# A change to a kernel

A Trainium2 kernel in raw Bass. Each change is traced through the code before it is run; then its result is given, and at the end why.

## The inputs

From the reference program:

~~~python
D_MODEL = 1024
BATCH = 1
SEQ = 1024
DEPTH = 2
N_META = 16
D_MIX = 1024
FOURIER_HEADS = 4
FOURIER_HEAD_DIM = 64
D_FOURIER = FOURIER_HEADS * FOURIER_HEAD_DIM
POOL_WINDOWS = (2, 4, 8, 16)
N_POOL_GROUPS = 4
POOL_GROUP_DIM = 64
D_POOL = N_POOL_GROUPS * POOL_GROUP_DIM
MLA_HEADS = 4
QK_NOPE_DIM = 128
QK_ROPE_DIM = 64
V_HEAD_DIM = 128
D_ATTN = MLA_HEADS * V_HEAD_DIM
Q_LORA_RANK = 384
KV_LORA_RANK = 256
ROPE_THETA = 10000.0
QUERY_BLOCK = 128
NORM_EPS = 1e-6
IN_SIZES = (D_FOURIER, D_FOURIER, D_POOL, D_POOL, Q_LORA_RANK, KV_LORA_RANK, QK_ROPE_DIM, D_ATTN)
D_IN = 2 * D_FOURIER + 2 * D_POOL + Q_LORA_RANK + KV_LORA_RANK + QK_ROPE_DIM + D_ATTN
DEPTH_2 = 1
PLE_DIM = 256
N_BRANCHES = 4
BRANCH_WIDTH = D_MODEL // 4
HEAD_DIM = 64
N_HEADS = BRANCH_WIDTH // HEAD_DIM
S5_GROUP_CH = 16
S5_GROUPS = BRANCH_WIDTH // S5_GROUP_CH
S5_STATE = 64
RWKV_DECAY_LORA = 64
RWKV_AAA_LORA = 64
RWKV_GATE_LORA = 128
D_FF = 4 * D_MODEL
QBLOCK = 128
LN_EPS = 1e-5
def setup_inputs(seed=0):
    out = dict(first_inputs(seed))
    for name, value in second_inputs(seed + 1).items():
        if name != "x":
            out[name + "_2"] = value
    return out
def setup_inputs(seed=0):
    import zlib
    import numpy as np
    out = dict(_drawn_inputs(seed))
    spreads = {}
    factors = {'q_norm_w': 3.501, 'kv_norm_w': 2.747}
    for name, (base, spread) in spreads.items():
        noise = np.random.default_rng([zlib.crc32(name.encode()), seed]).standard_normal(out[name].shape)
        drawn = base * np.exp(spread * noise) if base else spread * noise
        out[name] = __import__('jax').numpy.asarray(drawn.astype(out[name].dtype))
    for name, factor in factors.items():
        out[name] = (out[name] * factor).astype(out[name].dtype)
    return out
~~~

## The kernel

This version passes the check below. Parts that the changes do not touch are left out, as marked.

~~~python
from contextlib import ExitStack, contextmanager
from functools import partial
import math
import numpy as np
import concourse.bass as bass
from concourse import mybir
F32 = mybir.dt.float32
I32 = mybir.dt.int32
FR = mybir.dt.float32r
ACT = mybir.ActivationFunctionType
ALU = mybir.AluOpType
AX = mybir.AxisListType.X
# ... lines 13 to 38 left out
class Core:
# ... lines 40 to 56 left out
    def place(self, name, shape, at, dt=F32):
        base = -(-self.nc.sbuf_base // 32) * 32
        with self.scope():
            if at > base:
                self.tensors += 1
                self.ctx.enter_context(self.nc.sbuf_tensor(f"fill_{self.tensors}", [P, (at - base) // 4], F32))
            assert -(-self.nc.sbuf_base // 32) * 32 == at
# ... lines 64 to 113 left out
        self.core, self.tiles, self.taken = core, tiles, 0
# ... lines 115 to 214 left out
        self.core, self.g, self.acc, self.hi, self.lo, self.nch, self.ch = core, g, acc, hi, lo, nch, ch
# ... lines 216 to 242 left out
class ScaledProducts:
    AHEAD = 4
    def __init__(self, core, n, hi, lo, src, scale, nch, ch, r, r_cols, rows, sq, follows):
        self.core, self.n, self.hi, self.lo, self.src, self.scale = core, n, hi, lo, src, scale
# ... lines 247 to 287 left out
    def scalar_start(self, act, ready):
        for k in range(KT):
            ready(act, k)
            self.core.nc.scalar.activation(self.hi(k), self.src(k), ACT.Copy, scale=self.scale(k)).then_inc(self.x_hi, 1)
            if k in self.squares:
                n = self.squares.index(k)
# ... lines 294 to 300 left out
        self.core.nc.vector.scalar_tensor_tensor(out=self.lo(k), in0=self.src(k), scalar=self.scale(k),
                                                 in1=self.hi(k).bitcast(F32), op0=ALU.mult, op1=ALU.subtract) \
# ... lines 303 to 483 left out
class PairedProducts:
# ... lines 485 to 492 left out
        self.core, self.io, self.hi, self.lo, self.w = core, io, hi, lo, core.weights
# ... lines 494 to 501 left out
        self.slots, self.before, last = [], [], {}
# ... lines 503 to 565 left out
    def scalar_weight(self, act, x):
        p, j = divmod(x, 7)
        if j in (self.S1, self.S3, self.S2, self.S4):
            act.wait_ge(self.w_sums, 4 * p + (self.S1, self.S3, self.S2, self.S4).index(j) + 1)
# ... lines 570 to 586 left out
    def tensor_pair(self, pe, p):
        nc = self.core.nc
        for j in range(7):
# ... lines 590 to 599 left out
            for kk in range(KT // 2):
# ... lines 601 to 603 left out
                if p == 0 and j in (self.S1, self.S3, self.S2, self.A22):
                    pe.wait_ge(self.t_lo_done, 4 * kk + (self.S1, self.S3, self.S2, self.A22).index(j) + 1)
# ... lines 606 to 652 left out
        self.core.nc.vector.scalar_tensor_tensor(out=self.quarter(p, i), in0=self.quarter(p, i), scalar=scale, in1=self.r[:, cols],
                                                 op0=ALU.mult, op1=ALU.mult).then_inc(self.step, 1)
    def vector_first(self, dve, p):
        before = self.STEPS * p
# ... lines 657 to 666 left out
        before = self.STEPS * p
# ... lines 668 to 853 left out
        self.core, self.io, self.hi, self.lo, self.r, self.stage = core, io, hi, lo, r, stage
# ... lines 855 to 1096 left out
        self.core, self.dve, self.slots, self.row_step, self.counts_in = core, dve, slots, row_step, counts_in
# ... lines 1098 to 1427 left out
(M_IDENT, M_HEADS, M_BEFORE, M_UPTO, M_LOW0, M_NEG_AFTER, M_NEG_FROM, M_KEY_BEFORE, M_LEVEL) = range(9)
# ... lines 1429 to 1477 left out
        self.core, self.io, self.gates, self.ybr, self.y_hi, self.y_lo = core, io, gates, ybr, y_hi, y_lo
# ... lines 1479 to 1492 left out
        core, nc, w, io = self.core, self.core.nc, self.core.weights, self.io
# ... lines 1494 to 1597 left out
def attention_branches(core, io, gates, masks, vecs, ybr):
# ... lines 1599 to 1617 left out
    count = HEADS2 * NQ2
# ... lines 1619 to 1641 left out
    with core.phase("at_f_in", "at_f_out", "at_fb0", "at_fb1", "at_qk0", "at_qk1", "at_v_in", "at_s5_in", "at_ones",
# ... lines 1643 to 1695 left out
        def _(pool):
            nc.gpsimd.memset(one[:], 1.0).then_inc(ones_set, 1)
            pool.wait_ge(ones_set, 1)
            for n, mask in enumerate((M_IDENT, M_NEG_FROM, M_NEG_AFTER)):
                nc.gpsimd.tensor_copy(exact[:, n, :], masks[:, mask, :]).then_inc(exact_set, 1)
# ... lines 1701 to 1873 left out
def rwkv_branch(core, io, gates, masks, vecs, ybr):
# ... lines 1875 to 1892 left out
    with core.phase("zeroed", "rw_diff", "rw_mix", "rw_act", "rw_prod", "rw_saved", "lora_in", "rw_kk", "rw_sq",
                    "rw_sums", "rw_sqrt", "rw_wide", "rw_spread", "rw_normed", "rw_decay", "rw_ones", "rw_step",
                    *[f"rw_in{m}" for m in range(8)]) as \
            (block, zeroed, diff, mixed, acted, prod, saved, lora_in, kk_ready, sq_ready, sums_done, sqrt_ready,
# ... lines 1897 to 1961 left out
        def _(act):
# ... lines 1963 to 1969 left out
            for n in range(6):
# ... lines 1971 to 1980 left out
                ins.then_inc(saved, 1)
                if kind == 0:
                    act.wait_ge(saved, n + 1)
# ... lines 1984 to 1992 left out
        def _(pe):
            def head_sums():
                pe.wait_ge(sq_ready, 1)
                for j in range(2):
                    for t in range(8):
                        at = 16 * j + 2 * t
                        last = nc.tensor.matmul(core.psum[:, 4, at:at + 2], sq[:, j, t * P:(t + 1) * P],
# ... lines 2000 to 2012 left out
            for n in range(6):
                kind, j = n // 2, n % 2
                rows = (slice(0, 64), slice(64, P), slice(0, P))[kind]
                if n >= 2:
                    pe.wait_ge(saved, n - 1)
# ... lines 2018 to 2135 left out
def rwkv_chunks(core, gates, masks, raw, xs, mids, state, ybr, rows_kept):
    nc = core.nc
    psum = core.psum
    count = T2 // P
# ... lines 2140 to 2143 left out
    more = core.sb("gram_more", [P, 2, 4, P])
    low = ybr[:, 0:4, :].rearrange("p a t -> p (a t)").rearrange("p (l h n) -> p l h n", l=2 + LEVELS - 1, h=4)
    low_halves = ybr[:, 0:4, :].rearrange("p a t -> p (a t)").rearrange("p (l x h n) -> p l x h n", l=8, x=2, h=4)
    halves_of = [slice(0, 64), slice(64, P)]
    crossed = [(slice(0, 64), slice(64, P)), (slice(64, P), slice(0, 64))]
    gram = ybr[:, 6:8, :].rearrange("p a t -> p (a t)").rearrange("p (i h n) -> p i h n", i=4, h=4)
    inv = xs[:, 6:8, :].rearrange("p a t -> p (a t)").rearrange("p (b m) -> p b m", b=2)
    def AT(c):
        return low[:, c % 2]
    def level(n):
        return low_halves[:, 1 + n, 0]
    def inverses(c):
        return inv[:, c % 2, 0:512].rearrange("p (i h n) -> p i h n", i=2, h=4)
    def whole(c):
        return inv[:, c % 2, 512:1024].rearrange("p (h n) -> p h n", h=4)
    def saved(c, i):
        return 6 * c + (1, 3, 4, 5, 6)[i]
    def kept(c, i):
        return more[:, i - 1] if c % 2 and i else gram[:, 3 * (c % 2) + i]
    def here(c):
        return slice(c * P, c * P + P)
    def there(c):
        return slice(c * P + 4, c * P + 4 + P)
    def r(c):
        return xs[:, 0:2, here(c)]
    def k(c):
        return xs[:, 2:4, here(c)]
    def v(c):
        return xs[:, 4:6, here(c)]
    def x(c):
        return raw[:, 0:2, there(c)]
    def b(c):
        return raw[:, 2:4, there(c)]
    def half(h, at=0):
        return slice(at + h * CH2, at + (h + 1) * CH2)
    def half_mask(i, rows):
        return masks[rows, i, rows].unsqueeze(1).broadcast_to([64, 4, 64])
    def half_ident():
        return ident[:].unsqueeze(1).broadcast_to([P, 4, 64])
    def grams_of(i):
        return psum[:, 6:8, 256 * (i % 2):256 * (i % 2) + 256].rearrange("p e (j n) -> p e j n", j=2)
    def by_halves(four_heads):
        return four_heads.rearrange("p (j e) n -> p e j n", e=2)
    def two_by_two(i):
        return masks[:, i, :].unsqueeze(1).unsqueeze(1).broadcast_to([P, 2, 2, P])
    def pair_banks(g):
        return psum[:, 2 * g:2 * g + 2, P:2 * P].rearrange("p x (h n) -> p x h n", h=2)
    with core.phase("c_zeroed", "c_diff", "c_exp", "c_scaled", "c_padded", "c_T", "c_Tsaved", "c_gram", "c_gsaved",
                    "c_level", "c_first", "c_y", "c_ysaved", "c_xy", "c_inv", "c_rhs", "c_rsaved", "c_u", "c_usaved",
                    "c_out", "c_osaved", "c_state", "c_stepped", "c_chain", "c_ident", "c_whole") as \
            (block, zeroed, diff_ready, exp_done, scaled_ready, padded_ready, T_done, T_saved, gram_done, gram_saved,
             level_ready, first_ready, y_done, y_saved, xy_done, inv_ready, rhs_done, rhs_saved, u_done, u_saved,
             out_done, out_saved, state_done, state_ready, dve_step, ident_ready, whole_ready):
        @block.scalar
        def _(act):
            def exponentials(h, i):
                rel, ld = raw[:, 6:8, half(h, 4)], raw[:, 4:6, half(h, 4)]
                if i == 0:
                    nc.scalar.activation(ybr[:, 4:6, half(h)], rel, ACT.Exp, scale=-1.0).then_inc(exp_done, 1)
                if i == 1:
                    act.wait_ge(diff_ready, h + 1)
                    nc.scalar.activation(ld, ld, ACT.Exp).then_inc(exp_done, 1)
                if i == 2:
                    act.wait_ge(exp_done, 3 * h + 1)
                    nc.scalar.activation(rel, rel, ACT.Exp).then_inc(exp_done, 1)
            act.wait_ge(rows_kept, 64)
            for i in range(3):
                exponentials(0, i)
            for c in range(-1, count + 1):
                for n in range(1, LEVELS):
                    if 0 <= c < count:
                        for g in range(2):
                            act.wait_ge(y_done, 24 * c + 4 * n + 2 * g - 2)
                            rows = slice(0, P) if n < LEVELS - 1 else halves_of[0]
                            nc.scalar.activation(XY[rows, 2 * g:2 * g + 2, :].rearrange("p h n -> p (h n)"),
                                                 psum[rows, 2 * g, 0:P], ACT.Copy).then_inc(y_saved, 1)
                    if c >= 1 and n == 1:
                        act.wait_ge(rhs_done, 2 * c)
                        nc.scalar.activation(rhs[:, 0, :], psum[:, 4, 0:256], ACT.Copy).then_inc(rhs_saved, 1)
                    if c >= 1 and n == 2:
                        act.wait_ge(u_done, 2 * c)
                        nc.scalar.activation(rhs[:, 1, :], psum[:, 5, 0:256], ACT.Copy, scale=-1.0) \
                            .then_inc(u_saved, 1)
                    if c >= 1 and n == 3:
                        act.wait_ge(out_done, 2 * c)
                        if c == 1:
                            act.wait_ge(scaled_ready, 8)
                        nc.scalar.activation(ybr[:, BR_RWKV:BR_RWKV + 2, here(c - 1)],
                                             psum[:, 4, 0:256].rearrange("p (j n) -> p j n", j=2), ACT.Copy) \
# ... lines 2233 to 2239 stand in the diff
                    if c + 1 < count and n == 4:
                        act.wait_ge(T_done, 2 * c + 4)
                        nc.scalar.activation(tm[:, (c + 1) % 2, 2].rearrange("p j n -> p (j n)"), psum[:, 7, 0:256],
                                             ACT.Copy).then_inc(T_saved, 1)
        @block.vector
        def _(dve):
            link = chain(dve, dve_step)
            def scale(h, i):
                now, old = half(h), half(h, 4)
                ins = None
                if i == 0:
                    dve.wait_ge(exp_done, 3 * h + 1)
                    ins = nc.vector.tensor_tensor(raw[:, 2:4, old], raw[:, 2:4, old], ybr[:, 4:6, now], ALU.mult)
                if i == 1:
                    ins = nc.vector.tensor_tensor(xs[:, 2:4, now], xs[:, 2:4, now], ybr[:, 4:6, now], ALU.mult)
                if i == 2:
                    dve.wait_ge(exp_done, 3 * h + 2)
                    ins = nc.vector.tensor_tensor(raw[:, 0:2, old], raw[:, 0:2, old], raw[:, 4:6, old], ALU.mult)
                if i == 3:
                    dve.wait_ge(exp_done, 3 * h + 3)
                    ins = nc.vector.tensor_tensor(xs[:, 0:2, now], xs[:, 0:2, now], raw[:, 6:8, old], ALU.mult)
                ins.then_inc(scaled_ready, 1)
            for h in range(2):
                nc.vector.tensor_tensor(raw[:, 4:6, half(h, 4)], raw[:, 6:8, half(h, 4)], raw[:, 4:6, half(h, 4)],
                                        ALU.subtract).then_inc(diff_ready, 1)
            gates.vector(dve)
            for i in range(4):
                scale(0, i)
            gates.vector(dve)
            for c in range(-1, count + 1):
                f = c + 1
                X, XT = inverses(f)[:, 0], inverses(f)[:, 1]
                for n in range(1, LEVELS):
                    if 0 <= c < count:
                        for g in range(2):
                            dve.wait_ge(xy_done, 24 * c + 4 * n + 2 * g - 2)
                            if n < LEVELS - 1:
                                both = inverses(c)[:, :, 2 * g:2 * g + 2, :]
                                nc.vector.tensor_tensor(both, both, pair_banks(g), ALU.subtract).then_inc(inv_ready, 1)
                            else:
                                nc.vector.tensor_scalar(whole(c)[0:64, 2 * g:2 * g + 2, 64:P], pair_banks(g)[0:64, 1],
                                                        -1.0, None, ALU.mult).then_inc(inv_ready, 1)
# ... lines 2282 to 2288 stand in the diff
                        if f == 0:
                            for rows in halves_of:
# ... lines 2291 to 2296 stand in the diff
                                                    .broadcast_to([64, 2, 2, 64]), ALU.mult).then_inc(gram_saved, 1)
                        dve.wait_ge(gram_saved, saved(f, 1))
# ... lines 2299 to 2305 stand in the diff
                            link(nc.vector.tensor_tensor(grown[rows], state[rows, :, rows],
                                                         psum[rows, 5, 0:P].rearrange("p (j n) -> p j n", j=2),
                                                         ALU.add))
                        for rows in halves_of:
                            nc.vector.tensor_tensor(state[rows, :, rows], grown[rows],
                                                    mids[rows, 2, :, c - 1:c].broadcast_to([64, 2, 64]), ALU.mult) \
                                .then_inc(state_ready, 1)
                    if f < count and n == 3:
                        if f == 0:
# ... lines 2315 to 2321 stand in the diff
                                .then_inc(gram_saved, 1)
        @block.gpsimd
        def _(pool):
            def widen(c):
                pool.wait_ge(inv_ready, 12 * c + 10)
                for rows, other in crossed:
                    nc.gpsimd.tensor_copy(whole(c)[rows, :, rows], inverses(c)[other, 1]).then_inc(whole_ready, 1)
            pool.wait_ge(gates.core.weights.split_done, gates.g0 + gates.split_next + 1)
            pool.wait_ge(rows_kept, 64)
            for f in range(count):
                pool.wait_ge(gram_saved, saved(f, 0))
                for n in range(1, LEVELS - 1):
                    if f:
                        pool.wait_ge(y_done, 24 * (f - 1) + 4 * n)
                    for rows in halves_of:
                        nc.gpsimd.tensor_tensor(level(n)[rows], AT(f)[rows, :, rows], half_mask(M_LEVEL + n, rows),
                                                ALU.mult).then_inc(level_ready, 1)
                if f:
                    widen(f - 1)
            widen(count - 1)
            pool.wait_ge(whole_ready, 2 * count)
        @block.tensor
        def _(pe):
            def grams(c, i):
                one, two = ((b(c), x(c)), (x(c), b(c)), (k(c), x(c)), (b(c), r(c)), (k(c), r(c)))[i]
                for j in range(2):
                    for e, rows in enumerate(halves_of):
                        last = nc.tensor.matmul(psum[:, 6 + e, 256 * (i % 2) + j * P:256 * (i % 2) + j * P + P],
                                                one[rows, j, :], two[rows, j, :], start=True, stop=True)
                        if j == 1:
                            last.then_inc(gram_done, 1)
            def start(c, step):
                if step == 0:
                    pe.wait_ge(scaled_ready, 4 if c < count // 2 else 8)
# ... lines 2356 to 2363 stand in the diff
                                                   masks[:, M_IDENT, :])
                    last.then_inc(T_done, 1)
# ... lines 2366 to 2376 stand in the diff
                time_major, GT, RBT, RKT = tm[:, c % 2], kept(c, 0), kept(c, 1), kept(c, 2)
                if step == 0:
                    pe.wait_ge(gram_saved, saved(c, 2))
                    pe.wait_ge(T_saved, 2 * c + 2)
                    if c:
                        pe.wait_ge(state_ready, 2 * c)
                        pe.wait_ge(out_saved, c)
                    for j in range(2):
                        for rows in halves_of:
                            nc.tensor.matmul(psum[rows, 4, j * P:(j + 1) * P], x(c)[:, j, rows], state[:, j, :],
                                             start=True, stop=False)
                        for e in range(2):
                            hd = 2 * j + e
                            for rows in halves_of:
                                last = nc.tensor.matmul(psum[rows, 4, hd * 64:(hd + 1) * 64], GT[:, hd, rows],
                                                        time_major[:, 2, j, e * 64:(e + 1) * 64],
                                                        start=False, stop=(e == 1))
                                if hd == 3:
                                    last.then_inc(rhs_done, 1)
                if step == 1:
                    pe.wait_ge(rhs_saved, c + 1)
                    pe.wait_ge(inv_ready, 12 * c + 12)
                    pe.wait_ge(whole_ready, 2 * c + 2)
                    pe.wait_ge(zeroed, min(c, 1) + 1)
                    for hd in range(4):
                        cols = slice(hd * 64, (hd + 1) * 64)
                        for rows in halves_of:
                            last = nc.tensor.matmul(psum[rows, 5, cols], whole(c)[:, hd, rows], rhs[:, 0, cols],
                                                    start=True, stop=True)
                            if hd == 3:
                                last.then_inc(u_done, 1)
                if step == 2:
                    pe.wait_ge(u_saved, c + 1)
                    pe.wait_ge(gram_saved, saved(c, 4))
                    for j in range(2):
                        for rows in halves_of:
                            nc.tensor.matmul(psum[rows, 4, j * P:(j + 1) * P], state[:, j, rows], r(c)[:, j, :],
                                             start=True, stop=False)
                        for e, rows in enumerate(halves_of):
                            hd = 2 * j + e
                            nc.tensor.matmul(psum[rows, 4, j * P:(j + 1) * P], rhs[:, 1, hd * 64:(hd + 1) * 64],
                                             RBT[:, hd, :], start=False, stop=False)
                        for e, rows in enumerate(halves_of):
                            last = nc.tensor.matmul(psum[rows, 4, j * P:(j + 1) * P], time_major[:, 2, j, rows],
# ... lines 2421 to 2426 stand in the diff
                                hd = 2 * j + e
                                nc.tensor.matmul(psum[rows, 5, j * 64:(j + 1) * 64], time_major[:, 0, j, rows],
                                                 rhs[:, 1, hd * 64:(hd + 1) * 64], start=True, stop=False)
                            for e, rows in enumerate(halves_of):
                                last = nc.tensor.matmul(psum[rows, 5, j * 64:(j + 1) * 64], time_major[:, 1, j, rows],
                                                        time_major[:, 2, j, rows], start=False, stop=True)
                                if j == 1:
                                    last.then_inc(state_done, 1)
            for n in range(2):
                gates.wait_read(pe, gates.piece // KT - 2 + n)
            for c in range(-1, count + 1):
                X, XT = inverses(c)[:, 0], inverses(c)[:, 1]
                f = c + 1
                for n in range(1, LEVELS):
                    if 0 <= c < count:
                        if n < LEVELS - 1:
                            pe.wait_ge(level_ready, 10 * c + 2 * n)
                        for g in range(2):
                            if n == 1:
                                pe.wait_ge(first_ready, 2 * c + 2)
                            else:
                                pe.wait_ge(inv_ready, 12 * c + 2 * n + g - 3)
                            for hd in (2 * g, 2 * g + 1):
                                to = slice(64 * (hd % 2), 64 * (hd % 2) + 64)
                                if n == LEVELS - 1:
                                    last = nc.tensor.matmul(psum[0:64, 2 * g, to], AT(c)[0:64, hd, 64:P], X[0:64, hd, :],
                                                            start=True, stop=True)
                                    continue
                                for rows, other in crossed:
                                    last = nc.tensor.matmul(psum[other, 2 * g, to], level(n)[rows, hd, :], X[rows, hd, :],
                                                            start=True, stop=True)
                                    if hd % 2:
# ... lines 2459 to 2465 stand in the diff
                            pe.wait_ge(y_saved, 12 * c + 2 * n + g - 1)
                            if n == 1 and c:
                                pe.wait_ge(inv_ready, 12 * c + g - 1)
                            to = pair_banks(g)
                            for e in range(2):
                                hd = 2 * g + e
                                if n == LEVELS - 1:
                                    last = nc.tensor.matmul(to[0:64, 1, e, :], XY[0:64, hd, :], XT[0:64, hd, :],
                                                            start=True, stop=True)
                                    continue
                                for rows, other in crossed:
                                    nc.tensor.matmul(to[other, 0, e, :], XT[rows, hd, :], XY[rows, hd, :],
                                                     start=True, stop=True)
                                    last = nc.tensor.matmul(to[rows, 1, e, :], XY[rows, hd, :], XT[rows, hd, :],
                                                            start=True, stop=True)
                                    if e:
# ... lines 2482 to 2489 stand in the diff
        self.core, self.ident = core, ident
        self.at = self.FIN_AT
        self.yg = self.home("s5_rows", [P, S5_G, P])
        self.fin = h_all[:, 5:7, 0:T2].rearrange("p a (t n) -> p a t n", t=8)
        assert self.at == self.SMALL_AT
        self.pw = self.home("s5_powers", [P, 2, SC + 1, 8])
        self.aw = self.home("s5_shift_powers", [P, 3, 7, 8])
        self.bb = self.home("s5_bbar", [P, 3, 8, S5_CH])
        self.at = self.SHORT_AT
        self.par = self.home("s5_par", [P, 3, 8])
        self.bc = self.home("s5_bc", [P, 4, 8, S5_CH])
        self.tmp = self.home("s5_tmp", [P, 16, 8])
        self.rnd = self.home("s5_round", [P, 8], I32)
        self.products = self.home("s5_products", [P, 2, 4 * 8])
        self.at = self.LATE_AT
        self.u = self.home("s5_u", [P, 2, T2])
        self.ug = self.home("s5_ug", [P, S5_G, NCH])
        self.kt = self.home("s5_scan_tmp", [P, 2, 2, T2])
        self.hout = self.home("s5_out", [P, 2, S5_G, (SC + 1) * S5_CH])
        self.glu = self.home("s5_glu", [P, 2, 2, P])
        self.scratch = h_all[:, 3, 0:T2].rearrange("p (a n) -> p a n", a=2)
    def home(self, name, shape, dt=F32):
        at = self.at
        self.at += -(-4 * math.prod(shape[1:]) // 64) * 64
        return self.core.place(name, shape, at, dt)
    SEMAPHORES = ("s5_dve", "s5_exp", "s5_ang", "s5_sin", "s5_par_in", "s5_bc_in", "s5_u_in",
                  "s5_out_made", "s5_out_cleared")
    def begin(self, semaphores):
        (self.stepped, self.exp_ready, self.ang_ready, self.sin_ready, self.par_in, self.bc_in,
         self.u_in, self.out_made, self.out_cleared) = semaphores
    def sync_parameters(self, sp, io):
        sp.dma_start(self.par[:], io["s5_par"]).then_inc(self.par_in, 16)
        sp.dma_start(self.bc[:], io["s5_bc"]).then_inc(self.bc_in, 16)
    def load_rows(self, act, io):
        for m in range(2):
            act.dma_start(self.u[:, m, :], io["proj2"][P_S5 + m]).then_inc(self.u_in, 16)
            for i in range(SC):
                act.dma_start(self.ug[S5_CH * i:S5_CH * (i + 1), 8 * m:8 * m + 8, :],
                             io["proj2"][P_S5 + m].rearrange("(g c) (i n) -> i c g n", g=8, i=SC)[i]) \
                    .then_inc(self.u_in, 16)
    def wait_rows(self, eng):
        eng.wait_ge(self.u_in, 16 * 2 * (SC + 1))
    def scalar_clear(self, act):
        for e in range(2):
            rows = slice(64 * e, 64 * e + 64)
            for part in range(2):
                out = self.hout[rows, part].rearrange("p (t e) n -> p t e n", e=2)[:, :, 1 - e, :]
                self.core.nc.scalar.activation(out, self.ident[rows, 0:1].unsqueeze(2).broadcast_to(out.shape), ACT.Copy,
                                               scale=0.0).then_inc(self.out_cleared, 1)
    def scalar_step(self, act):
        act.wait_ge(self.par_in, 16)
        self.core.nc.scalar.activation(self.tmp[:, 0, :], self.par[:, 2, :], ACT.Exp).then_inc(self.exp_ready, 1)
    def scalar_angle(self, act):
        nc, tmp = self.core.nc, self.tmp
        act.wait_ge(self.ang_ready, 1)
        nc.scalar.activation(tmp[:, 1, :], tmp[:, 1, :], ACT.Exp).then_inc(self.exp_ready, 1)
        nc.scalar.activation(tmp[:, 4, :], tmp[:, 2, :], ACT.Sin).then_inc(self.sin_ready, 1)
        nc.scalar.activation(tmp[:, 5, :], tmp[:, 2, :], ACT.Sin, scale=0.5).then_inc(self.sin_ready, 1)
    def vector(self, dve):
        nc = self.core.nc
        self.link = link = chain(dve, self.stepped)
        def tt(o, a, b_, op):
            link(nc.vector.tensor_tensor(o, a, b_, op))
        def ts(o, a, s1, s2, op0, op1=ALU.bypass):
            link(nc.vector.tensor_scalar(o, a, s1, s2, op0, op1) if s2 is not None
                 else nc.vector.tensor_scalar(o, a, s1, None, op0))
        self.tt, self.ts = tt, ts
    def cmul(self, out_re, out_im, ar, ai, br, bi, p, q):
        tt = self.tt
        tt(p, ar, br, ALU.mult)
        tt(q, ai, bi, ALU.mult)
        tt(p, p, q, ALU.subtract)
        tt(q, ar, bi, ALU.mult)
        tt(out_im, ai, br, ALU.mult)
        tt(out_im, out_im, q, ALU.add)
        return p
    def vector_angle(self, dve):
        nc, tt, ts, link, rnd = self.core.nc, self.tt, self.ts, self.link, self.rnd
        lre, lim = self.par[:, 0, :], self.par[:, 1, :]
        dt, mag, ang, turns, t1 = (self.tmp[:, i, :] for i in (0, 1, 2, 3, 10))
# ... lines 2570 to 2881 left out
def output_and_mlp(core, io, gates, ybr, r, vecs, ones, ident):
# ... lines 2883 to 2900 left out
    kept = [[core.place("w_kept", [P, KT, P], at + n * row, FR) for at in kept_at] for n in range(2)]
# ... lines 2902 to 3139 left out
        self.core, self.half, self.tiles, self.sm, self.bank = core, half, tiles, small, bank
# ... lines 3141 to 3240 left out
        self.core.nc.scalar.activation(self.x(k), self.x(k), ACT.Identity, bias=self.b(k), scale=self.g(k)) \
# ... lines 3242 to 3247 left out
class BlockMlp:
# ... lines 3249 to 3257 left out
    def __init__(self, core, io, x, x_hi, x_lo, hidden, total, r, values, firsts, norms, semaphores):
        self.core, self.io, self.x, self.x_hi, self.x_lo, self.hidden = core, io, x, x_hi, x_lo, hidden
# ... lines 3260 to 3285 left out
        self.act_ops, self.dve_ops, self.banks, self.before, latest = [0], [0], [], [], {4: None, 0: None, 2: None}
        for e, (half, kind, q, d, end) in enumerate(self.doubles):
# ... lines 3288 to 3303 left out
        self.last = self.chunks.index((1, 1, 0, 0, 0))
        self.last_double = self.doubles.index((1, 1, 0, 0, self.last + 3))
    def where(self, j):
        return self.chunks[j]
    def double(self, j):
        return next(e for end, e in sorted(self.ended.items()) if end >= j)
    def operand(self, j):
        half, second, q, pair, group = self.where(j)
        place = self.ORDERS[second].index(q)
# ... lines 3313 to 3378 left out
        return self.slot(self.core.weights.sums, j) if self.where(j)[2] in self.SUMS else self.raw[j % 3][:, 0:4]
# ... lines 3380 to 3500 left out
    def total_part(self, e, below, c):
        half, kind, q, d, end = self.doubles[e]
# ... lines 3503 to 3510 left out
        self.core.nc.scalar.activation(self.first_part(e, below, c), self.bank_pair(e), ACT.Copy, scale=scale) \
# ... lines 3512 to 3529 left out
    def value(self, pe, m):
        e = self.doubles.index((0, 2, None, m, None))
# ... lines 3532 to 3537 left out
    def make(self, block):
        nc, core, w = self.core.nc, self.core, self.core.weights
        before, after = self.firsts
# ... lines 3541 to 3605 left out
        def _(pe):
            for j in range(self.n):
# ... lines 3608 to 3612 left out
                if j == self.chunks.index((0, 1, 0, 0, 0)):
# ... lines 3614 to 3637 left out
        def _(act):
# ... lines 3639 to 3642 left out
            def squared(e, below, c):
                half, kind, q, d, end = self.doubles[e]
# ... lines 3645 to 3655 left out
            for j in range(self.n):
                e = self.ended.get(j - 2)
                half, kind, q, d, end = self.doubles[e or 0]
# ... lines 3659 to 3666 left out
                half, kind, q, d, end = self.doubles[e or 0]
# ... lines 3668 to 3750 left out
        def _(dve):
# ... lines 3752 to 3775 left out
            def gate_values(m):
                part = self.total[:, m, :]
                e = self.doubles.index((0, 2, None, m, None))
# ... lines 3779 to 3781 left out
            def gated_sum(m):
                part = self.total[:, m, :]
                e = self.doubles.index((0, 2, None, m, None))
# ... lines 3785 to 3795 left out
            for j in range(self.n):
# ... lines 3797 to 3799 left out
                half, kind, q, d, end = self.doubles[e or 0]
# ... lines 3801 to 3827 left out
                half, kind, q, d, end = self.doubles[e or 0]
# ... lines 3829 to 3837 left out
                if j == self.chunks.index((0, 1, 0, 0, 0)):
# ... lines 3839 to 3928 left out
def second_tables():
# ... lines 3930 to 3934 left out
    m[:, M_BEFORE] = r < c
    m[:, M_UPTO] = r <= c
# ... lines 3937 to 3977 left out
        core = Core(nc, ctx)
# ... lines 3979 to 3988 left out
        core.weights = Weights(core, tiles)
# ... lines 3990 to 4015 left out
~~~

## The check

Each version is built for the chip and then run in the instruction-level simulator with its race detector on. The run must end, and the outputs must be finite and agree with the reference within bounds. A version can fail by a data race, a semaphore race, a deadlock, NaN or inf, wrong values, a read of memory that it has not written, or a refusal by the build. The simulator fills memory that was never written with NaN and refuses most reads of bytes that still belong to an earlier tile. The race detector takes semaphore waits and drains, with what follows from them, as order. Queue order serves between TensorE's matmuls and transposes, except in the row-tile case below; on another engine it does not order a compute instruction's write after an earlier compute instruction's read, whatever the distance. It also counts as data races, when nothing orders them, two engines on one PSUM bank and 32-partition quadrant, reads included; two matmuls from different row tiles of one tiling mode into one bank and quadrant; and two Pool instructions in which different Q7 cores both read or both write the same 16 partitions, the cores being counted from each operand's start partition. A wait on an engine's compute instruction covers its earlier compute instructions. Most reads of SBUF or PSUM bytes last written under another tensor's name are refused, padding included.

## Change 1, to the kernel above

~~~diff
--- before.py
+++ after.py
@@ -2233,7 +2233,9 @@
                             .then_inc(out_saved, 1)
                     if c == 0 and n <= 3:
                         exponentials(1, n - 1)
-                    if c + 1 < count and n == 3:
+                    if c + 1 < count and n == 4:
+                        if c >= 1:
+                            act.wait_ge(state_done, 2 * c)
                         act.wait_ge(T_done, 2 * c + 3)
                         nc.scalar.activation(tm[:, (c + 1) % 2, 0:2].rearrange("p a j n -> p (a j n)"), psum[:, 6, :],
                                              ACT.Copy).then_inc(T_saved, 1)
@@ -2282,7 +2284,7 @@
                     if c == 0 and n <= 4:
                         scale(1, n - 1)
                     if f < count and n == 1:
-                        dve.wait_ge(gram_done, 10 * f + 4)
+                        dve.wait_ge(gram_done, 10 * f + 2)
                         nc.vector.tensor_tensor(by_halves(AT(f)), grams_of(0), two_by_two(M_BEFORE), ALU.mult) \
                             .then_inc(gram_saved, 1)
                     if f < count and n == 2:
@@ -2291,6 +2293,7 @@
                                 nc.vector.tensor_copy(ident[rows], masks[rows, M_IDENT, rows]).then_inc(ident_ready, 1)
                         if f < 2:
                             nc.vector.memset(whole(f)[64:P, :, 0:64], 0.0).then_inc(zeroed, 1)
+                        dve.wait_ge(gram_done, 10 * f + 4)
                         for rows in halves_of:
                             nc.vector.tensor_tensor(by_halves(X)[rows], grams_of(1)[rows, :, :, rows],
                                                     masks[rows, M_LOW0, rows].unsqueeze(1).unsqueeze(1)
@@ -2299,7 +2302,7 @@
                         for rows, other in crossed:
                             link(nc.vector.tensor_tensor(XT[other], AT(f)[rows, :, rows], half_mask(M_LEVEL, rows),
                                                          ALU.mult))
-                    if 1 <= c < count and n == 3:
+                    if 1 <= c < count and n == 4:
                         dve.wait_ge(state_done, 2 * c)
                         grown = rhs[:, 2, 0:P].rearrange("p (j n) -> p j n", j=2)
                         for rows in halves_of:
@@ -2315,7 +2318,7 @@
                             dve.wait_ge(ident_ready, 2)
                         nc.vector.tensor_tensor(X, half_ident(), X, ALU.subtract).then_inc(first_ready, 1)
                         nc.vector.tensor_tensor(XT, half_ident(), XT, ALU.subtract).then_inc(first_ready, 1)
-                    for i, at, mask in ((2, 4, M_BEFORE), (3, 5, M_UPTO), (4, 6, M_UPTO)):
+                    for i, at, mask in ((2, 5, M_BEFORE), (3, 5, M_UPTO), (4, 6, M_UPTO)):
                         if f < count and n == at:
                             dve.wait_ge(gram_done, 10 * f + (8, 8, 10)[i - 2])
                             nc.vector.tensor_tensor(by_halves(kept(f, i - 2)), grams_of(i), two_by_two(mask), ALU.mult) \
@@ -2356,8 +2359,10 @@
                     if c:
                         pe.wait_ge(gram_saved, saved(c - 1, 4))
                     grams(c, 0)
+                if step == 1:
+                    pe.wait_ge(gram_saved, saved(c, 0))
                     grams(c, 1)
-                if step == 1:
+                if step == 2:
                     pe.wait_ge(gram_saved, saved(c, 1))
                     for n in range(4):
                         last = nc.tensor.transpose(psum[:, 6, n * P:(n + 1) * P], (b(c), k(c))[n // 2][:, n % 2, :],
@@ -2366,11 +2371,11 @@
                     for j in range(2):
                         last = nc.tensor.transpose(psum[:, 7, j * P:(j + 1) * P], v(c)[:, j, :], masks[:, M_IDENT, :])
                     last.then_inc(T_done, 1)
-                if step == 2:
+                if step == 3:
                     pe.wait_ge(T_saved, 2 * c + 2)
                     grams(c, 2)
                     grams(c, 3)
-                if step == 3:
+                if step == 4:
                     pe.wait_ge(gram_saved, saved(c, 3))
                     grams(c, 4)
             def end(c, step):
@@ -2421,6 +2426,7 @@
                                                     RKT[:, 2 * j + e, :], start=False, stop=True)
                             if j == 1:
                                 last.then_inc(out_done, 1)
+                if step == 3:
                     if c + 1 < count:
                         for j in range(2):
                             for e, rows in enumerate(halves_of):
@@ -2459,7 +2465,7 @@
                                         last.then_inc(y_done, 1)
                             if n == LEVELS - 1:
                                 last.then_inc(y_done, 2)
-                    if c >= 1 and n <= 3:
+                    if c >= 1 and n <= 4:
                         end(c - 1, n - 1)
                     if 0 <= c < count:
                         for g in range(2):
@@ -2482,8 +2488,8 @@
                                         last.then_inc(xy_done, 1)
                             if n == LEVELS - 1:
                                 last.then_inc(xy_done, 2)
-                    if f < count and n in (1, 3, 4, 6):
-                        start(f, (1, 3, 4, 6).index(n))
+                    if f < count and n != 3:
+                        start(f, (1, 2, 4, 5, 6).index(n))
 class S5Inputs:
     FIN_AT, SMALL_AT, LATE_AT, SHORT_AT = 44032, 52224, 57344, 192512
     def __init__(self, core, ident, h_all):
~~~

### Trace

1. The hunks in order.
 - ACT: the `tm[:, (c + 1) % 2, 0:2]` copy out of bank 6 moves from n == 3 to n == 4 and gains `act.wait_ge(state_done, 2 * c)` for c >= 1.
 - DVE: the n == 1 wait drops from `10 * f + 4` to `10 * f + 2`; `10 * f + 4` now stands at n == 2, after the memset.
 - DVE: the state update (bank 5, `rhs[:, 2]`, `state`) moves from n == 3 to n == 4.
 - DVE: gram 2 moves from n == 4 to n == 5.
 - PE `start`: five steps instead of four. Gram 1 gets its own step, with `gram_saved, saved(c, 0)`.
 - PE `end`: the state matmuls become step 3. The calls now run for n <= 4, and `start` runs at n = 1, 2, 4, 5, 6.

2. The constants. `y_done` advances 24 per c: 4 for each ordinary n plus 4 (2 per g) for the last, so n runs 1..6 and LEVELS is 7. `inv_ready` and `y_saved` advance 12 per c. `gram_done` advances 2 per gram, 10 per f. `gram_saved` advances 1, 2, 1, 1, 1, which agrees with `saved` = 6c + (1, 3, 4, 5, 6). `(1, 2, 4, 5, 6).index(n)` with `n != 3` maps n to steps 0..4 and never raises.

3. Banks 6 and 7, first trip (c = -1, f = 0).
 - n = 1: PE writes gram 0 in columns 0:256, `gram_done` 2. DVE waits 2, reads, `gram_saved` 1.
 - n = 2: does PE write columns 256:512 while DVE still reads columns 0:256 of the same banks? That would be a bank conflict, since the Trainium skill's PSUM page says disjoint columns of one bank and quadrant still collide. The added `pe.wait_ge(gram_saved, saved(c, 0))` holds PE until 1. Then `gram_done` reaches 4, DVE waits 4, and its two reads take `gram_saved` to 3.
 - n = 4: PE waits 3, transposes into bank 6 (`T_done` 1) and bank 7 (`T_done` 2). ACT waits 2c+3 = 1 and 2c+4 = 2, so `T_saved` is 2.
 - n = 5: PE waits `T_saved` 2, writes grams 2 and 3, `gram_done` 8. DVE waits 8 for both reads; `gram_saved` 5.
 - n = 6: PE waits `saved(c, 3)` = 5, writes gram 4, `gram_done` 10; `gram_saved` 6.
 - The next f starts with `saved(c - 1, 4)` = 6. Every writer follows every reader here, on each trip.

4. Row tiles in those banks. `grams` puts the K = 64 row halves in different banks (`6 + e`), and separating gram 1 from gram 0 keeps that, so no new pair of row tiles meets in one bank.

5. The `tm` slot. At a middle trip, c = 3, ACT writes `tm[:, 0]` for chunk 4, the slot chunk 2 used. Its readers are `end(2, 0)` to `end(2, 3)`, the last being the state matmuls, now at n = 4. In PE's n = 4 body `end` stands before `start`, so the waited `T_done` follows them, and MATMULs complete in program order by the PSUM page. The new wait is also exact: `end(0, 3)` makes `state_done` 2, `end(2, 3)` makes it 6 = 2c. The separate copy into `[..., 2]` waits on the later `T_done` 2c+4.

6. Can `state_done` go unmet? `end(c - 1, 3)` issues when c < count; ACT needs it for 1 <= c < count - 1, DVE for 1 <= c < count. The last DVE wait, c = count - 1, is met by `end(count - 2, 3)`. At c = count, step 3 issues nothing and nobody waits.

7. Bank 5 and `state`. The u product is read by ACT at n = 2; step 2 waits `u_saved, c + 1`, so the step 3 writes come after it on PE's queue. DVE reads after `state_done` 2c, at n = 4. The next write to bank 5 is `end(c, 1)`, behind `end(c, 0)`'s `state_ready, 2 * c`. DVE's write of `state` follows step 2's reads through the same `state_done`. `grown` is rewritten only after PE has waited the previous `state_ready`, which covers DVE's earlier read of it. `rhs[:, 1]`, read by step 3, is next written by ACT after a later `u_done`. These orders are complete.

8. Bank 4: `out` is written at n = 3 and ACT reads it then; PE's state matmuls go to bank 5, and `end(c, 0)` waits `out_saved, c`.

9. What did the lowered wait at n = 1 cover besides gram 1? It guards the write of `AT(f)`, whose old readers are PE at outer f-2, n = 6, and Pool's levels for f-2. Gram 0 is issued by PE after both (Pool through `level_ready`), so `10f + 2` suffices. At n = 2 `XT` of f overwrites what Pool's `widen(f - 2)` read. DVE's n = 2 `xy_done` waits follow `end(c - 1, 1)` on PE, which waits `whole_ready` for exactly that chunk. The memset for f < 2 touches `whole(f)` before its first PE reader, which waits `zeroed`.

10. Kept grams. `kept(f, 0)` shares its place with `kept(f - 2, 0)`, read by `end(c - 1, 0)` at n = 1; RBT and RKT are read at n = 3. DVE writes after `gram_done` from PE's n = 5 or 6, later on the queue.

11. Does n = 2 or n = 4 make a cycle?
 - At n = 2 PE waits for DVE's n = 1 gram, which needs gram 0 and, at c = 0, `scale(1, 0)` with `exp_done` 4. ACT supplies that at its own n = 1, after copies PE has already fed.
 - At n = 4 ACT first does both `y_saved` copies, then waits `state_done`; `end` step 3 waits nothing before its matmuls. PE then needs `y_saved` (done) and `gram_saved` 6f+3 (DVE n = 2).
 - DVE at n = 4 needs only `xy_done` and `state_done`; at n = 5 it does the `inv_ready` work before waiting for grams 2 and 3. PE's n = 5 needs `T_saved`, left by ACT's n = 4. No loop forms.

12. DVE's own reads after writes. X at n = 3 follows `dve.wait_ge(gram_saved, saved(f, 1))`. XT goes through `link`, whose body is left out; at c = -1 and 0 no state update ever stood between XT and its n = 3 reader, so moving that update removes no order.

13. No new tensor, operand form or space appears. The riskiest new access is gram 1 written beside DVE's read of gram 0, closed by `pe.wait_ge(gram_saved, saved(c, 0))`; next is the `tm` overwrite against the later state matmuls, closed by `T_done` and `state_done`. No fault was found, so the forecast is that the version passes.

Verdict before the run: it passes the check (chance of passing: 90 in 100).

### Result

The version passed the check. It also gave the right result on a Trainium2 chip.

## Why change 1 passed

A near version failed with a data race:

~~~text
RaceCondition: Single-core race (core 0)
WRITE(state_131) without proper synchronization with prior op READ(state_131) which is PE instruction #9016, but this WRITE is only synchronized with PE instructions through #9001.
Prior Instruction I-16354 :  PE Matmult wait:S[c_gsaved_16]>=6 out=[dt.float32@psum_set+2048:[[4096, 64], [1, 128]]] in=[dt.float32@rw_mixed_129_set:[[8192, 128], [1, 128]], dt.float32@state_131_set:[[256, 128], [1, 64]]] start_tensor_calc=True stop_tensor_calc=False tile_size=(128, 64) tile_position=(0, 0) 
[cut]
~~~

From that version to this one (the hunks that bear on the fault; 4 others are left out):

~~~diff
--- before.py
+++ after.py
@@ -2303,5 +2303,5 @@
                             link(nc.vector.tensor_tensor(XT[other], AT(f)[rows, :, rows], half_mask(M_LEVEL, rows),
                                                          ALU.mult))
-                    if 1 <= c < count and n == 3:
+                    if 1 <= c < count and n == 4:
                         dve.wait_ge(state_done, 2 * c)
                         grown = rhs[:, 2, 0:P].rearrange("p (j n) -> p j n", j=2)
@@ -2429,5 +2428,4 @@
                                 last.then_inc(out_done, 1)
                 if step == 3:
-                    pe.wait_ge(u_saved, c + 1)
                     if c + 1 < count:
                         for j in range(2):
@@ -2469,7 +2467,5 @@
                                 last.then_inc(y_done, 2)
                     if c >= 1 and n <= 4:
-                        end(c - 1, (0, 1, 3, 2)[n - 1])
-                    if f < count and n == 5:
-                        start(f, 3)
+                        end(c - 1, n - 1)
                     if 0 <= c < count:
                         for g in range(2):
~~~

The easiest place to break is `state`. `end` step 2 reads it as `state[:, j, rows]`, and DVE overwrites it after `dve.wait_ge(state_done, 2 * c)`. `state_done` is incremented by the state matmuls of step 3, which do not read `state`, so the wait protects the step 2 reads only if step 2 was issued first. `end(c - 1, n - 1)` does that: step 2 at n = 3, step 3 at n = 4. The check's rule that a wait on an engine's compute instruction covers its earlier compute instructions then covers the reads, and the Trainium skill's PSUM page has MATMULs complete in program order.

The near version called `end(c - 1, (0, 1, 3, 2)[n - 1])`, so step 3 came at n = 3 and step 2 at n = 4, after the increment. Its message fits step 2 of chunk 0: `c_gsaved` >= 6 is `saved(0, 4)`, and the output at 2048 floats is bank 4 (2048 / 512). The write is likely DVE's update at c = 1, then at n == 3. #9001 is likely the last n = 3 XY product, awaited through `xy_done`; #9016 lies beyond it.

With the order restored, step 2's own `pe.wait_ge(u_saved, c + 1)` precedes step 3, so the near version's extra copy of that wait is not needed.

The trace in hindsight. The forecast was right. Step 7 decided it: DVE's write of `state` follows step 2's reads through `state_done`. Step 13 ranked the gram banks and `tm` as riskiest, not this place.

Step 11 is false in "DVE at n = 4 needs only `xy_done` and `state_done`": at c = 0, `scale(1, 3)` also waits `exp_done` 6, which ACT's `exponentials(1, 2)` supplies at n = 3, so no cycle follows. Step 5 is false in "Its readers are `end(2, 0)` to `end(2, 3)`": step 1 reads `whole` and `rhs`, not `tm`; the readers are steps 0, 2 and 3. Step 9's list of the old readers of `AT(f)` is incomplete: DVE's own n = 2 writes of `XT` for f - 2 read that slot too, and the `first_ready` that PE waits for before gram 0 of f covers them.

Step 12 rested partly on the left-out body of `link`; the pass settles that doubt and the deadlock question for the simulator. The chip gave the right result as well.

To carry over. When matmul groups on one queue are reordered, check that the group whose semaphore releases an overwrite still comes after every group that reads the overwritten buffer, including readers that do not increment that semaphore.
